# A change to a kernel

A Trainium2 kernel in raw Bass. Each change is traced through the code before it is run; then its result is given, and at the end why.

## The inputs

From the reference program:

~~~python
D_MODEL = 1024
BATCH = 1
SEQ = 256
DEPTH = 1
HEAD_DIM = 64
N_HEADS = D_MODEL // HEAD_DIM
MOBA_HEADS = N_HEADS // 2
DIL_HEADS = N_HEADS - MOBA_HEADS
MOBA_WIDTH = MOBA_HEADS * HEAD_DIM
DIL_WIDTH = DIL_HEADS * HEAD_DIM
MIX_WIDTH = MOBA_WIDTH + DIL_WIDTH
IN_WIDTH = 3 * MIX_WIDTH
MOBA_BLOCK = 256
MOBA_TOPK = 3
MOBA_Q_CHUNK = 32
DIL_PAIRS = ((128, 1), (512, 4), (2048, 16))
DIL_BLOCK = 128
REL_BUCKETS = 32
REL_MAX_EXACT = 16
REL_MAX_DIST = 2048
PEER_HEADS = 8
PEER_N_KEYS = 128
PEER_N_EXPERTS = PEER_N_KEYS * PEER_N_KEYS
PEER_TOPK = 16
PEER_DK = 128
PEER_CHUNK = 128
DEEPNORM_ALPHA = (2 * DEPTH) ** 0.25
DEEPNORM_BETA = (8 * DEPTH) ** -0.25
LN_EPS = 1e-5
NEG_INF = -1e30
kernel_name = "hybrid_moba_dilated_peer_block"
_drawn_inputs = setup_inputs
def setup_inputs(seed: int = 0) -> dict:
    key = jax.random.key(seed)
    ks = jax.random.split(key, 17)
    f32 = jnp.float32
    def nrm(k, shape, s):
        return jax.random.normal(k, shape, f32) * s
    beta = DEEPNORM_BETA
    col_scale = jnp.concatenate([
        jnp.ones((2 * MOBA_WIDTH,), f32), jnp.full((MOBA_WIDTH,), beta, f32),
        jnp.ones((2 * DIL_WIDTH,), f32), jnp.full((DIL_WIDTH,), beta, f32)])
    return {
        "x": nrm(ks[0], (BATCH, SEQ, D_MODEL), 1.0),
        "c": nrm(ks[1], (BATCH, D_MODEL), 1.0),
        "w_ada": nrm(ks[2], (DEPTH, D_MODEL, 6 * D_MODEL), 0.2 * D_MODEL ** -0.5),
        "b_ada": nrm(ks[3], (DEPTH, 6 * D_MODEL), 0.01),
        "w_in": nrm(ks[4], (DEPTH, D_MODEL, IN_WIDTH), D_MODEL ** -0.5) * col_scale,
        "rel_bias": nrm(ks[5], (N_HEADS, REL_BUCKETS), 0.2),
        "gn_moba": 1.0 + nrm(ks[6], (DEPTH, MOBA_WIDTH), 0.02),
        "gn_dil": 1.0 + nrm(ks[7], (DEPTH, DIL_WIDTH), 0.02),
        "w_out": nrm(ks[8], (DEPTH, MIX_WIDTH, D_MODEL), beta * MIX_WIDTH ** -0.5),
        "ln1_g": 1.0 + nrm(ks[9], (DEPTH, D_MODEL), 0.02),
        "ln1_b": nrm(ks[10], (DEPTH, D_MODEL), 0.02),
        "w_q_peer": nrm(ks[11], (DEPTH, D_MODEL, PEER_HEADS * PEER_DK), D_MODEL ** -0.5),
        "sub_keys": nrm(ks[12], (DEPTH, 2, PEER_N_KEYS, PEER_DK // 2), (PEER_DK // 2) ** -0.5),
        "peer_u": nrm(ks[13], (DEPTH, PEER_N_EXPERTS, D_MODEL), beta * D_MODEL ** -0.5),
        "peer_v": nrm(ks[14], (DEPTH, PEER_N_EXPERTS, D_MODEL), beta),
        "ln2_g": 1.0 + nrm(ks[15], (DEPTH, D_MODEL), 0.02),
        "ln2_b": nrm(ks[16], (DEPTH, D_MODEL), 0.02),
    }
def setup_inputs(seed=0):
    import zlib
    import numpy as np
    out = dict(_drawn_inputs(seed))
    spreads = {}
    factors = {'gn_moba': 11.416, 'gn_dil': 12.071, 'ln2_g': 8.351, 'ln2_b': 8.225}
    for name, (base, spread) in spreads.items():
        noise = np.random.default_rng([zlib.crc32(name.encode()), seed]).standard_normal(out[name].shape)
        drawn = base * np.exp(spread * noise) if base else spread * noise
        out[name] = __import__('jax').numpy.asarray(drawn.astype(out[name].dtype))
    for name, factor in factors.items():
        out[name] = (out[name] * factor).astype(out[name].dtype)
    return out
~~~

## The kernel

This version passes the check below. Parts that the changes do not touch are left out, as marked.

~~~python
import math
from contextlib import ExitStack
import numpy as np
import concourse.bass as bass
from concourse import mybir
F32 = mybir.dt.float32
I32 = mybir.dt.int32
U32 = mybir.dt.uint32
ALU = mybir.AluOpType
ACT = mybir.ActivationFunctionType
AX = mybir.AxisListType
P = 128
D = 1024
T = 256
NT = T // P
KC = D // P
HD = 64
NH = 16
CH = 512
BUCKETS = 32
ROW = 384
MASKED = -1e30
ALPHA = 2.0 ** 0.25
EPS = 1e-5
SCALE = HD ** -0.5
PH = 8
NK = 128
TOPK = 16
SLOTS = PH * TOPK
PAIR = 2 * TOPK
TURNS = SLOTS // PAIR
RING = 8
WRING = 4
TAKEN = -3e38
DIAGS = 4
STREAM = [("ada", 0), ("ada", 1), ("ada", 2), ("ada", 3), ("in", 0), ("in", 1), ("ada", 4), ("ada", 5), ("in", 2),
          ("ada", 6), ("in", 3), ("ada", 7), ("in", 4), ("ada", 8), ("ada", 9), ("in", 5), ("ada", 10), ("ada", 11),
          ("out", 0), ("out", 1), ("q", 0), ("q", 1)]
G1, SH2, SC2, G2 = range(4)
UNITS = [(0, 0, 0, 0), (0, 0, 1, 0), (1, 0, 0, 0), (0, 1, 0, 0), (0, 1, 1, 0), (1, 0, 0, 1), (1, 0, 1, 0), (1, 0, 1, 1),
         (1, 1, 0, 0), (1, 1, 0, 1), (1, 1, 1, 0), (1, 1, 1, 1)]
PLAN = (
    [("bias",)] + [("wsum", c) for c in range(4)] + [("modc",), ("qk", 0, 0), ("qk", 0, 1), ("qk", 1, 0), ("qk", 1, 1)]
    + [("wsum", 4), ("wsum", 5)] + [("tflip", j) for j in range(4)]
    + [("modrow", 0), ("modrow", 1), ("S", 0), ("S", 1), ("v", 0, 0), ("wsum", 6), ("Tr", 0), ("Tr", 1), ("modrow", 2),
       ("v", 0, 1), ("PV", 0), ("PV", 1), ("S", 2), ("qk", 2, 0), ("wsum", 7), ("Tr", 2), ("modrow", 3), ("qk", 2, 1),
       ("PV", 2), ("qk", 3, 0), ("wsum", 8), ("modrow", 4), ("qk", 3, 1), ("wsum", 9)]
    + [("tflip", j) for j in range(4, 8)]
    + [("modrow", 5), ("S", 3), ("S", 4), ("v", 1, 0), ("wsum", 10), ("Tr", 3), ("Tr", 4), ("S", 5), ("PV", 3), ("PV", 4),
       ("v", 1, 1), ("modrow", 6), ("ny", 0), ("Tr", 5), ("S", 6), ("yT", 0, 0), ("yT", 0, 1), ("PV", 5), ("Tr", 6), ("S", 7),
       ("wo", 0, 0), ("PV", 6), ("Tr", 7), ("S", 8), ("wsum", 11), ("wo", 0, 1), ("modrow", 7), ("PV", 7), ("ln1a", 0),
       ("Tr", 8), ("S", 9), ("PV", 8), ("rows2",), ("ln1b", 0), ("Tr", 9), ("S", 10), ("PV", 9), ("hT", 0, 0), ("hT", 0, 1),
       ("Tr", 10), ("S", 11), ("q", 0, 0), ("PV", 10), ("Tr", 11), ("s", 0, 0, 0), ("s", 0, 0, 1), ("PV", 11), ("q", 0, 1),
       ("free", 0), ("ny", 1), ("yT", 1, 0), ("yT", 1, 1), ("route", 0), ("wo", 1, 0), ("free", 1), ("wo", 1, 1), ("free", 2),
       ("ln1a", 1), ("q", 0, 2), ("q", 0, 3), ("s", 0, 1, 0), ("s", 0, 1, 1), ("s", 0, 2, 0), ("s", 0, 2, 1), ("s", 0, 3, 0),
       ("s", 0, 3, 1), ("ln1b", 1), ("hT", 1, 0), ("hT", 1, 1), ("dots", 0), ("dots", 1), ("q", 1, 2), ("slots", 0),
       ("slots", 1), ("dots", 2), ("slots", 2), ("dots", 3), ("slots", 3), ("q", 1, 3), ("route", 1), ("q", 1, 0),
       ("q", 1, 1), ("dots", 4), ("slots", 4), ("dots", 5), ("slots", 5)] + [("s", 1, i, z) for i in range(4) for z in range(2)]
# ... lines 59 to 64 left out
CHUNK = {key: n for n, key in enumerate(STREAM)}
STEP_BANKS = 6
NO_FILL = ("ny", "ln1a", "ln1b", "route", "rows2", "madd", "wsum", "free", "dots", "slots")
FILLS = [s for s in PLAN if s[0] not in NO_FILL]
LATE = [("wo", t, n) for t in range(NT) for n in range(2)]
PLACE = {s: (n % STEP_BANKS, n // STEP_BANKS) for n, s in enumerate(s for s in FILLS if s not in LATE)}
PLACE |= {s: (STEP_BANKS + n % 2, n // 2) for n, s in enumerate(LATE)}
def unit_heads(u):
    t, g, par, half = UNITS[u]
    b0, n = (0, 4) if t == 0 else (2 * half, 2)
    return b0, n, 8 * g + 4 * par + b0
class Steps:
    def __init__(self, eng, sem):
        self.eng, self.sem, self.n = eng, sem, 0
    def then(self, ins):
        ins.then_inc(self.sem, 1)
        self.n = self.n + 1
    def settle(self):
        self.eng.wait_ge(self.sem, self.n)
    def settle_here(self, gate):
        self.settle()
        self.eng.sem_inc(gate, 1)
def build(nc, A, out):
    ctx = ExitStack()
    with ctx:
        def sb(name, shape, dt=F32):
            return ctx.enter_context(nc.sbuf_tensor(name, shape, dt))
        def sem(name):
            return ctx.enter_context(nc.semaphore(name))
        ring = sb("ring", [P, RING, 2 * D])
        wring = ring[:].rearrange("p r c -> p (r c)").rearrange("p (w k n) -> p w k n", w=WRING, k=KC)
# ... lines 96 to 99 left out
        hT = hT_yT[:].rearrange("p (k t) -> p k t", k=KC)
# ... lines 101 to 103 left out
        QT = QT_h2T[:].rearrange("p (b t) -> p b t", b=KC)
        h2T = QT_h2T[:].rearrange("p (t k c) -> p t k c", t=NT, k=KC)
        KT_qT = sb("KT_qT", [P, KC * T])
        KT = KT_qT[:].rearrange("p (b t) -> p b t", b=KC)
# ... lines 108 to 118 left out
        acc = sb("acc", [P, 4, CH])
# ... lines 120 to 123 left out
        onehot = probT[0:BUCKETS, 0, 0:ROW]
        maskrow = probT[0:NH, 1, 0:ROW]
        biasrow = prob[0:NH, 0, 0:ROW]
        relT = sb("relT", [BUCKETS, NH])
        consts = sb("consts", [P, 2 * P + TOPK])
        ident, flip, iota = consts[:, 0:P], consts[:, P:2 * P], consts[:, 2 * P:2 * P + TOPK]
        ones = sb("ones", [P, P])
        zeros = sb("zeros", [P, P])
        cin = sb("cin", [P, KC])
        ctanh = sb("ctanh", [P, KC])
        cact = sb("cact", [P, KC])
        badac = sb("badac", [P, 2 * KC])
        modc = sb("modc", [P, 2 * KC])
# ... lines 137 to 153 left out
        pij = sb("pij", [P, 2, TOPK], U32)
        eq = acc[:, 3, :].rearrange("p (z k n) -> p z k n", z=2, k=TOPK)
        eij = sb("eij", [P, 2, TOPK])
        esum = sb("esum", [P, TOPK])
        bdiff = sb("bdiff", [P, TOPK])
        bexp = sb("bexp", [P, TOPK])
        bsum = sb("bsum", [P, 2])
        e_all = sb("e_all", [P, NT * SLOTS], I32)
        g_all = sb("g_all", [P, NT * SLOTS])
        pre = sb("pre", [P, PAIR])
        gel = sb("gel", [P, PAIR])
        idx = sb("idx", [P, 2, TOPK], I32)
        bank = [ctx.enter_context(nc.psum_tensor(f"bank{i}", [P, CH], F32))[:] for i in range(STEP_BANKS)]
        fsum = ctx.enter_context(nc.psum_tensor("fsum", [P, 2, CH], F32))
        bank += [fsum[:, 0, :], fsum[:, 1, :]]
        bank_full = [sem(f"bank_full{i}") for i in range(len(bank))]
        bank_free = [sem(f"bank_free{i}") for i in range(len(bank))]
        w_in = [sem(f"w_in{i}") for i in range(WRING)]
        c_in, bias_in, xT_in, consts_in, x_in, rows_in, ln_in, gnsk_in = (sem(n) for n in (
            "c_in", "bias_in", "xT_in", "consts_in", "x_in", "rows_in", "ln_in", "gnsk_in"))
        wq_in = {"high": sem("wq_high_in"), "low": sem("wq_low_in")}
        biasrow_out, hankel_in = sem("biasrow_out"), sem("hankel_in")
        tanh_ready, cact_ready, hT_ready = sem("tanh_ready"), sem("cact_ready"), sem("hT_ready")
        acc_ready = sem("acc_ready")
        negmax_ready, exp_ready = sem("negmax_ready"), sem("exp_ready")
        sq_ready, y_normed = sem("sq_ready"), sem("y_normed")
        mean_ready, std_ready = sem("mean_ready"), sem("std_ready")
        normed_ready, x1_ready, h2_ready, rows2_ready = sem("normed_ready"), sem("x1_ready"), sem("h2_ready"), sem("rows2_ready")
        set_ready = sem("set_ready")
        dve_step, act_step, pool_step = sem("dve_step"), sem("act_step"), sem("pool_step")
        dve_gate, pool_gate = sem("dve_gate"), sem("pool_gate")
        best_ready, bexp_ready, e_ready = sem("best_ready"), sem("bexp_ready"), sem("e_ready")
        idx_staged = sem("idx_staged")
        slot_in = [sem(f"slot_in{i}") for i in range(RING)]
        slot_free = sem("slot_free")
        dots_ready, gelu_ready, diag_ready = sem("dots_ready"), sem("gelu_ready"), sem("diag_ready")
        f_ready, f_taken, out_ready, out_done = sem("f_ready"), sem("f_taken"), sem("out_ready"), sem("out_done")
        def filled(eng, step):
            b, n = PLACE[step]
            eng.wait_ge(bank_full[b], n + 1)
            return bank[b]
        def freed(step):
            return bank_free[PLACE[step][0]]
        def settle_bank(eng, step):
            b, n = PLACE[step]
            eng.wait_ge(bank_free[b], n + 1)
        def chunk(eng, key):
            n = CHUNK[key]
            eng.wait_ge(w_in[n % WRING], 16 * (n // WRING + 1))
            return wring[:, n % WRING]
        def query_weights(eng, t, i):
            if t == 0 and i < 2:
                return lambda k, w=chunk(eng, ("q", 0)): w[:, k, :]
            part = "low" if i < 2 else "high"
            eng.wait_ge(wq_in[part], 32)
            w = [half.rearrange("p (k n) -> p k n", n=CH) for half in halves[part]]
            return lambda k: w[k // (KC // 2)][:, k % (KC // 2), :]
        def chunk_used(eng, key):
            m, c = key
            if m == "ada":
                eng.wait_ge(acc_ready, c + 1)
            elif m == "in":
                filled(eng, (("qk", 0, 1), ("qk", 1, 1), ("v", 0, 1), ("qk", 2, 1), ("qk", 3, 1), ("v", 1, 1))[c])
            else:
                raise ValueError("nothing follows this chunk")
        block = ctx.enter_context(nc.Block())
        @block.sync
        def _(sp):
            sp.dma_start(cin[:], A["c"]).then_inc(c_in, 16)
            sp.dma_start(badac[:], A["b_ada_c"]).then_inc(c_in, 16)
            for name, dst in (("relT", relT[:]), ("onehot", onehot), ("maskrow", maskrow)):
                sp.dma_start(dst, A[name]).then_inc(bias_in, 16)
            sp.dma_start(consts[:], A["consts"]).then_inc(consts_in, 16)
            def load(n):
                if n >= WRING:
                    chunk_used(sp, STREAM[n - WRING])
                sp.dma_start(wring[:, n % WRING], A["w"][n].rearrange("p (k n) -> p k n", k=KC)).then_inc(w_in[n % WRING], 16)
            load(0)
            load(1)
            load(2)
            load(3)
            sp.dma_start(xT, A["xT"].rearrange("p (k t) -> p k t", k=KC)).then_inc(xT_in, 16)
            load(4)
            load(5)
            settle_bank(sp, ("bias",))
            sp.dma_start(A["scratch"], biasrow).then_inc(biasrow_out, 16)
            sp.wait_ge(biasrow_out, 16)
            shifts = bass.AP(A["scratch"].tensor, 0, [[1, P], [ROW, NH], [1, T]])
            sp.dma_start(hankel, shifts).then_inc(hankel_in, 16)
            for n in range(WRING + 2, len(STREAM) - 1):
                load(n)
                if n == 7:
                    sp.dma_start(mod[:].rearrange("p r c -> p (r c)"), A["b_ada_r"].broadcast_to([P, 4 * D])).then_inc(rows_in, 16)
                if n == 8:
                    sp.dma_start(x[:], A["x"].rearrange("(t p) c -> p t c", p=P)).then_inc(x_in, 16)
                    sp.dma_start(gn[:], A["gn"]).then_inc(gnsk_in, 16)
                    sp.dma_start(skT[:], A["skT"]).then_inc(gnsk_in, 16)
                if n == 13:
                    sp.dma_start(lnw[:].rearrange("p r c -> p (r c)"), A["ln"].broadcast_to([P, 4 * D])).then_inc(ln_in, 16)
            def load_half(part, z):
                n = CHUNK[("q", 1 if part == "high" else 0)]
                sp.dma_start(halves[part][z], A["w"][n, :, 2 * D * z:2 * D * z + 2 * D]).then_inc(wq_in[part], 16)
            settle_bank(sp, ("S", len(UNITS) - 1))
            load_half("high", 0)
            filled(sp, ("yT", 1, 0))
            filled(sp, ("yT", 1, 1))
            load_half("high", 1)
            filled(sp, ("PV", len(UNITS) - 1))
            load_half("low", 0)
            filled(sp, ("wo", 1, 1))
            load_half("low", 1)
            for t in range(NT):
                sp.wait_ge(out_ready, t + 1)
                sp.dma_start(out[0, P * t:P * t + P, :], V_x1[:, t, :]).then_inc(out_done, 16)
            sp.wait_ge(out_done, 16 * NT)
        @block.tensor
        def _(pe):
            def open_bank(step):
                b, n = PLACE[step]
                if n:
                    pe.wait_ge(bank_free[b], n)
                return bank[b], bank_full[b]
            def product(dst, lhs, rhs, n=KC):
                for k in range(n):
                    last = nc.tensor.matmul(dst, lhs(k), rhs(k), start=(k == 0), stop=(k == n - 1))
                return last
            def slot(turn, s, opens=False):
                if opens:
                    for step in LATE[-2:]:
                        settle_bank(pe, step)
                pe.wait_ge(diag_ready, turn * PAIR + (s + 1))
                for n in range(2):
                    last = nc.tensor.matmul(fsum[:, n, :], diag[:, s % DIAGS, :],
                                            ring[:, s % RING, D + CH * n:D + CH * n + CH], start=opens, stop=False)
                last.then_inc(slot_free, 1)
            for step in PLAN:
                kind = step[0]
                if kind == "slots":
                    for s in (2 * step[1], 2 * step[1] + 1):
                        slot(0, s, opens=(s == 0))
                if kind in NO_FILL:
                    continue
                dst, full = open_bank(step)
                if kind == "bias":
                    pe.wait_ge(bias_in, 48)
                    nc.tensor.matmul(dst[0:NH, 0:ROW], relT[:], onehot, start=True, stop=True).then_inc(full, 1)
                elif kind == "modc":
                    pe.wait_ge(set_ready, 1)
                    for c in range(4):
                        pe.wait_ge(acc_ready, c + 1)
                        for j in range(4):
                            last = nc.tensor.matmul(dst[:, 4 * c + j:4 * c + j + 1], acc[:, c, P * j:P * j + P],
                                                    ones[:, 0:1], start=True, stop=True)
                    last.then_inc(full, 1)
                elif kind == "qk":
                    c, i = step[1:]
                    key = ("in", (0, 1, 3, 4)[c])
                    w = chunk(pe, key)
                    pe.wait_ge(hT_ready, 1)
                    for j in range(2):
                        last = product(dst[:, T * j:T * j + T], lambda k: w[:, k, P * (2 * i + j):P * (2 * i + j) + P],
                                       lambda k: hT[:, k, :])
                    last.then_inc(full, 1)
                elif kind == "v":
                    g, t = step[1:]
                    w = chunk(pe, ("in", 2 + 3 * g))
                    product(dst[:], lambda k: hT[:, k, P * t:P * t + P], lambda k: w[:, k, :]).then_inc(full, 1)
                elif kind == "tflip":
                    pe.wait_ge(consts_in, 16)
                    pe.wait_ge(hankel_in, 16)
                    nc.tensor.matmul(dst[:], flip, H_s[:, CH * step[1]:CH * step[1] + CH], start=True, stop=True).then_inc(full, 1)
                elif kind == "modrow":
                    pe.wait_ge(set_ready, 1)
                    pe.wait_ge(acc_ready, step[1] + 5)
                    nc.tensor.matmul(dst[:], ones[:], acc[:, step[1] % 4, :], start=True, stop=True).then_inc(full, 1)
                elif kind == "S":
                    t, g, par, half = UNITS[step[1]]
                    b0, n, _ = unit_heads(step[1])
                    for i in range(2):
# ... lines 333 to 336 left out
                    for j in range(n):
                        last = nc.tensor.matmul(dst[:, keys * j:keys * j + keys], QT[r, 4 * g + b0 + j, P * t:P * t + P],
                                                KT[r, 4 * g + b0 + j, 0:keys], start=True, stop=True)
                    last.then_inc(full, 1)
                elif kind == "Tr":
                    pe.wait_ge(exp_ready, step[1] + 1)
                    pe.wait_ge(consts_in, 16)
                    for j in range(4):
                        last = nc.tensor.transpose(dst[:, P * j:P * j + P], prob[:, step[1] % 2, P * j:P * j + P], ident)
                    last.then_inc(full, 1)
                elif kind == "PV":
                    t, g, par, half = UNITS[step[1]]
# ... lines 349 to 352 left out
                    for j in range(n):
                        c = D // 2 * g + P * (b0 + j) + HD * par
                        for kt in range(t + 1):
                            at = P * ((t + 1) * j + kt)
                            last = nc.tensor.matmul(dst[:, HD * j:HD * j + HD], probT[:, step[1] % 2, at:at + P],
                                                    V_x1[:, kt, c:c + HD], start=(kt == 0), stop=(kt == t))
                    last.then_inc(full, 1)
                elif kind == "yT":
                    t, g = step[1:]
                    pe.wait_ge(y_normed, 2 * t + 2)
                    for j in range(4):
                        last = nc.tensor.transpose(dst[:, P * j:P * j + P], y[:, t, P * (4 * g + j):P * (4 * g + j) + P], ident)
                    last.then_inc(full, 1)
                elif kind == "wo":
                    t, n = step[1:]
                    w = chunk(pe, ("out", n))
                    settle_bank(pe, ("yT", t, 0))
                    settle_bank(pe, ("yT", t, 1))
                    product(dst[:], lambda k: yT[:, t, k, :], lambda k: w[:, k, :]).then_inc(full, 1)
                elif kind == "hT":
                    t, i = step[1:]
                    pe.wait_ge(h2_ready, t + 1)
                    for j in range(4):
                        last = nc.tensor.transpose(dst[:, P * j:P * j + P], h2[:, t, P * (4 * i + j):P * (4 * i + j) + P], ident)
                    last.then_inc(full, 1)
                elif kind == "q":
                    t, i = step[1:]
# ... lines 380 to 382 left out
                    for j in range(2):
                        c = P * (2 * (i % 2) + j)
                        last = product(dst[:, P * j:P * j + P], lambda k: w(k)[:, c:c + P], lambda k: h2T[:, t, k, :])
                    last.then_inc(full, 1)
                elif kind == "s":
                    t, i, z = step[1:]
                    pe.wait_ge(gnsk_in, 32)
                    settle_bank(pe, ("q", t, i))
                    r = slice(HD * z, HD * z + HD)
                    for j in range(2):
                        last = nc.tensor.matmul(dst[:, P * j:P * j + P], qT[r, t, 2 * i + j, :], skT[r, :], start=True, stop=True)
                    last.then_inc(full, 1)
            for t in range(NT):
                if t:
                    pe.wait_ge(f_taken, 2 * t)
                    for n in range(2):
                        nc.tensor.matmul(fsum[:, n, :], zeros[:], prob[:, 0, :], start=True, stop=False)
                with pe.Fori(TURNS * t if t else 1, TURNS * (t + 1)) as turn:
                    for s in range(PAIR):
                        slot(turn, s)
                for n in range(2):
                    last = nc.tensor.matmul(fsum[:, n, 0:1], zeros[:], prob[:, 0, 0:1], start=False, stop=True)
                last.then_inc(f_ready, 1)
        @block.scalar
        def _(act):
            own = Steps(act, act_step)
            act.wait_ge(set_ready, 1)
            act.wait_ge(c_in, 32)
            nc.scalar.activation(ctanh[:], cin[:], ACT.Tanh, scale=0.5).then_inc(tanh_ready, 1)
            def route_exp(head):
                act.wait_ge(best_ready, head + 1)
                nc.scalar.activation(bexp[:], bdiff[:], ACT.Exp, accum_out=bsum[:, 0:1]).then_inc(bexp_ready, 1)
            def gelus(turn, p0, p1):
                for p in range(p0, p1):
                    act.wait_ge(dots_ready, turn * (PAIR // 2) + (p + 1))
                    nc.scalar.activation(gel[:, 2 * p:2 * p + 2], pre[:, 2 * p:2 * p + 2], ACT.Gelu).then_inc(gelu_ready, 1)
            def load_sqrt():
                own.settle()
                own.then(nc.scalar.activation(spare[:], epsc[:], ACT.Sqrt))
            def evacuate(step, dst, src):
                nc.scalar.copy(dst, src).then_inc(freed(step), 1)
            def deviation(i, z):
                load_sqrt()
                act.wait_ge(mean_ready, i + 1)
                own.settle()
                own.then(nc.scalar.activation(junk[:], z, ACT.Square, bias=lnst[:, i, 2:3], accum_out=lnst[:, i, 3:4]))
                own.settle()
                nc.scalar.activation(lnst[:, i, 4:5], lnst[:, i, 3:4], ACT.Sqrt, bias=epsc[:], scale=1.0 / D).then_inc(std_ready, 1)
            for step in PLAN:
                kind = step[0]
# ... lines 433 to 442 left out
                elif kind == "S":
                    t = UNITS[step[1]][0]
                    _, n, _ = unit_heads(step[1])
                    keys = P * (t + 1)
                    act.wait_ge(negmax_ready, step[1] + 1)
                    for j in range(n):
                        part = prob[:, step[1] % 2, keys * j:keys * j + keys]
                        last = nc.scalar.activation(part, part, ACT.Exp, bias=negmax[:, step[1], j:j + 1],
                                                    accum_out=psum_p[:, step[1], j:j + 1])
                    last.then_inc(exp_ready, 1)
                elif kind == "Tr":
                    if step[1] >= 2:
                        b, n = PLACE[("PV", step[1] - 2)]
                        act.wait_ge(bank_full[b], n + 1)
                    evacuate(step, probT[:, step[1] % 2, :], filled(act, step)[:])
                elif kind == "ny":
# ... lines 459 to 483 left out
                elif kind == "free":
                    if step[1] == 0:
                        act.wait_ge(acc_ready, 12)
                        filled(act, ("q", 0, 1))
                        act.sem_inc(slot_free, RING // 2)
# ... lines 489 to 493 left out
            def turn_body(turn, routes):
                gelus(turn, 0, 2)
                if routes:
                    route_exp(2 * turn + 2)
                gelus(turn, 2, 8)
                if routes:
                    route_exp(2 * turn + 3)
                gelus(turn, 8, 16)
            with act.Fori(1, TURNS) as turn:
                turn_body(turn, True)
            deviation(NT, V_x1[:, 0, :])
            with act.Fori(TURNS, NT * TURNS - 1) as turn:
                turn_body(turn, True)
            turn_body(NT * TURNS - 1, False)
            deviation(NT + 1, V_x1[:, 1, :])
        @block.vector
        def _(dve):
            own = Steps(dve, dve_step)
            nc.vector.memset(ones[:], 1.0)
            nc.vector.memset(zeros[:], 0.0)
            nc.vector.memset(epsc[:], EPS).then_inc(set_ready, 1)
            def normalise(i, gate, f, res, z):
                for n in range(2):
                    src, ready, taken = f[n]
                    own.settle()
                    dve.wait_ge(*ready)
                    nc.vector.tensor_tensor(acc[:, n, :], src, gate[:, CH * n:CH * n + CH], ALU.mult).then_inc(taken[0], 1)
                    dve.wait_ge(*taken)
                    own.then(nc.vector.scalar_tensor_tensor(z[:, CH * n:CH * n + CH], res[:, CH * n:CH * n + CH], ALPHA,
                                                            acc[:, n, :], ALU.mult, ALU.add, accum_out=lnst[:, i, n:n + 1]))
                own.settle()
                nc.vector.tensor_scalar(lnst[:, i, 2:3], lnst[:, i, 0:1], lnst[:, i, 1:2], -1.0 / D,
                                        ALU.add, ALU.mult).then_inc(mean_ready, 1)
            def centre(i, z):
                dve.wait_ge(std_ready, i + 1)
                own.then(nc.vector.reciprocal(lnst[:, i, 5:6], lnst[:, i, 4:5]))
                own.settle()
                return nc.vector.tensor_scalar(z, z, lnst[:, i, 2:3], lnst[:, i, 5:6], ALU.add, ALU.mult)
            def dots(turn, t, p0, p1):
                for p in range(p0, p1):
                    for s in (2 * p, 2 * p + 1):
                        r = s % RING
                        dve.wait_ge(slot_in[r], turn * (16 * PAIR // RING) + 16 * (s // RING + 1))
                        last = nc.vector.tensor_tensor_reduce(ring[:, r, 0:D], ring[:, r, 0:D], h2[:, t, :], 1.0, 0.0,
                                                              ALU.mult, ALU.add, pre[:, s:s + 1])
                    last.then_inc(dots_ready, 1)
                    dve.wait_ge(gelu_ready, turn * (PAIR // 2) + (p + 1))
                    for s in (2 * p, 2 * p + 1):
                        dve.wait_ge(slot_free, turn * PAIR + (RING + s - DIAGS + 1))
                        nc.vector.tensor_scalar(diag[:, s % DIAGS, :], ident, gel[:, s:s + 1],
                                                g_all[:, bass.ds(turn * PAIR + s, 1)], ALU.mult, ALU.mult).then_inc(diag_ready, 1)
            def route(turn, both, h):
                def settle():
                    own.settle_here(dve_gate)
# ... lines 548 to 587 left out
                settle()
                own.then(nc.vector.scalar_tensor_tensor(esum[:], eij[:, 0, :], float(NK), eij[:, 1, :], ALU.mult, ALU.add))
                settle()
                at = turn * PAIR + TOPK * h
                here = bass.ds(at, TOPK)
                nc.vector.tensor_copy(e_all[:, here], esum[:]).then_inc(e_ready, 1)
                dve.wait_ge(bexp_ready, turn * 2 + (h + 1))
                own.then(nc.vector.reciprocal(bsum[:, 1:2], bsum[:, 0:1]))
                settle()
                own.then(nc.vector.tensor_scalar(g_all[:, here], bexp[:], bsum[:, 1:2], None, ALU.mult))
                settle()
            for step in PLAN:
                kind = step[0]
                if kind == "bias":
                    dve.wait_ge(bias_in, 48)
                    src = filled(dve, step)
                    nc.vector.tensor_tensor(biasrow, src[0:NH, 0:ROW], maskrow, ALU.add).then_inc(freed(step), 1)
                    dve.wait_ge(tanh_ready, 1)
                    own.then(nc.vector.tensor_scalar(ctanh[:], ctanh[:], 1.0, 0.5, ALU.add, ALU.mult))
                    own.settle()
                    nc.vector.tensor_tensor(cact[:], ctanh[:], cin[:], ALU.mult).then_inc(cact_ready, 1)
                elif kind == "modc":
                    src = filled(dve, step)
                    nc.vector.tensor_tensor(modc[:], src[:, 0:2 * KC], badac[:], ALU.add).then_inc(freed(step), 1)
                    settle_bank(dve, step)
                    own.then(nc.vector.tensor_scalar(modc[:, KC:], modc[:, KC:], 1.0, None, ALU.add))
                    own.settle()
                    dve.wait_ge(xT_in, 16)
                    for k in range(KC):
                        last = nc.vector.tensor_scalar(hT[:, k, :], xT[:, k, :], modc[:, KC + k:KC + k + 1], modc[:, k:k + 1],
                                                       ALU.mult, ALU.add)
                    last.then_inc(hT_ready, 1)
                elif kind == "wsum":
                    c = step[1]
                    w = chunk(dve, ("ada", c))
                    if c >= 4:
                        filled(dve, ("modc",) if c < 8 else ("modrow", c - 8))
                    dve.wait_ge(cact_ready, 1)
                    part = acc[:, c % 4, :]
                    own.then(nc.vector.tensor_scalar(part, w[:, 0, :], cact[:, 0:1], None, ALU.mult))
                    for k in range(1, KC):
                        own.settle()
                        ins = nc.vector.scalar_tensor_tensor(part, w[:, k, :], cact[:, k:k + 1], part, ALU.mult, ALU.add)
                        if k < KC - 1:
                            own.then(ins)
                    ins.then_inc(acc_ready, 1)
                elif kind == "madd":
                    m = step[1]
                    dve.wait_ge(rows_in, 16)
                    src = filled(dve, ("modrow", m))
                    part = mod[:, m // 2, CH * (m % 2):CH * (m % 2) + CH]
                    one = 0.0 if m // 2 == SH2 else 1.0
                    nc.vector.scalar_tensor_tensor(part, src[:], one, part, ALU.add, ALU.add).then_inc(freed(("modrow", m)), 1)
                elif kind == "S":
                    u = step[1]
                    t, g, par, half = UNITS[u]
                    b0, n, j0 = unit_heads(u)
                    keys = P * (t + 1)
# ... lines 646 to 654 left out
                    nc.vector.scalar_tensor_tensor(view, src[:].rearrange("p (j k) -> p j k", j=n), SCALE,
                                                   toep[:, j0:j0 + n, P * (1 - t):T], ALU.mult, ALU.add).then_inc(freed(step), 1)
                    settle_bank(dve, step)
                    nc.vector.tensor_reduce(negmax[:, u, 0:n], view, AX.X, ALU.max, negate=True).then_inc(negmax_ready, 1)
                elif kind == "PV":
                    u = step[1]
# ... lines 661 to 667 left out
                    nc.vector.tensor_tensor(dst, src[:, 0:HD * n].rearrange("p (j c) -> p j c", j=n),
                                            prec[:, u, 0:n].unsqueeze(2).broadcast_to([P, n, HD]), ALU.mult).then_inc(freed(step), 1)
                elif kind == "ny":
                    t = step[1]
# ... lines 672 to 674 left out
                    for g in range(2):
                        half = y[:, t, CH * g:CH * g + CH]
                        nc.vector.tensor_scalar(half, half, ystat[:, t, 2, g:g + 1], None, ALU.mult).then_inc(y_normed, 1)
                elif kind == "yT":
                    t, g = step[1:]
                    dve.wait_ge(gnsk_in, 32)
                    src = filled(dve, step)
                    nc.vector.tensor_tensor(yT[:, t, 4 * g:4 * g + 4, :], src[:].rearrange("p (j c) -> p j c", j=4),
                                            gn[:, 4 * g:4 * g + 4].unsqueeze(2).broadcast_to([P, 4, P]),
                                            ALU.mult).then_inc(freed(step), 1)
                elif kind == "ln1a":
                    t = step[1]
                    dve.wait_ge(x_in, 16)
                    f = [(bank[PLACE[("wo", t, n)][0]][:], (bank_full[PLACE[("wo", t, n)][0]], PLACE[("wo", t, n)][1] + 1),
                          (bank_free[PLACE[("wo", t, n)][0]], PLACE[("wo", t, n)][1] + 1)) for n in range(2)]
                    normalise(t, mod[:, G1, :], f, x[:, t, :], x[:, t, :])
                elif kind == "ln1b":
# ... lines 692 to 696 left out
                    own.settle()
                    nc.vector.tensor_tensor(h2[:, t, :], h2[:, t, :], mod[:, SH2, :], ALU.add).then_inc(h2_ready, 1)
                    dve.wait_ge(h2_ready, t + 1)
                    if t:
# ... lines 701 to 703 left out
                elif kind == "route":
                    head = step[1]
                    dve.wait_ge(consts_in, 16)
                    for z in range(2):
                        settle_bank(dve, ("s", 0, head // 2, z))
# ... lines 709 to 718 left out
            def turn_body(turn, t, routes):
                dots(turn, t, 0, 2)
                if routes:
                    route(turn + 1, scores_of(2 * turn + 2), 0)
                dots(turn, t, 2, 8)
                if routes:
                    route(turn + 1, scores_of(2 * turn + 3), 1)
                dots(turn, t, 8, 16)
            flat = H_s[:].rearrange("p (g z n) -> p g z n", z=2, n=NK)
            def scores_of(head):
                return flat[:, bass.ds(head, 1)].rearrange("p g z n -> p (g z) n")
            def ln2(t):
                f = [(fsum[:, n, :], (f_ready, t + 1), (f_taken, 2 * t + n + 1)) for n in range(2)]
                normalise(NT + t, mod[:, G2, :], f, V_x1[:, t, :], V_x1[:, t, :])
                own.then(centre(NT + t, V_x1[:, t, :]))
                own.settle()
                own.then(nc.vector.tensor_tensor(V_x1[:, t, :], V_x1[:, t, :], lnw[:, 2, :], ALU.mult))
                own.settle()
                nc.vector.tensor_tensor(V_x1[:, t, :], V_x1[:, t, :], lnw[:, 3, :], ALU.add).then_inc(out_ready, 1)
            with dve.Fori(1, TURNS) as turn:
                own.n = turn * (2 * route_steps) + base
# ... lines 740 to 751 left out
        def _(pool):
            own = Steps(pool, pool_step)
            pool.wait_ge(ln_in, 16)
            for m in range(2, 6):
                settle_bank(pool, ("modrow", m))
            filled(pool, ("tflip", 7))
            own.then(nc.gpsimd.tensor_tensor(H_s[:, 0:D], lnw[:, 1, :], mod[:, SC2, :], ALU.mult))
            own.settle()
            own.then(nc.gpsimd.tensor_tensor(mod[:, SH2, :], mod[:, SH2, :], H_s[:, 0:D], ALU.add))
            own.then(nc.gpsimd.tensor_tensor(mod[:, SC2, :], mod[:, SC2, :], lnw[:, 0, :], ALU.mult))
            own.settle()
            pool.sem_inc(rows2_ready, 1)
            pool.wait_ge(normed_ready, 1)
            filled(pool, ("PV", len(UNITS) - 1))
            own.then(nc.gpsimd.tensor_tensor(V_x1[:, 0, :], x[:, 0, :], lnw[:, 0, :], ALU.mult))
            own.settle()
            nc.gpsimd.tensor_tensor(V_x1[:, 0, :], V_x1[:, 0, :], lnw[:, 1, :], ALU.add).then_inc(x1_ready, 1)
            with pool.Fori(0, NT * TURNS) as turn:
                for h in range(2):
                    pool.wait_ge(e_ready, turn * 2 + (h + 1))
                    pool.sem_inc(pool_gate, 1)
                    nc.gpsimd.tensor_copy(idx[:, h, :], e_all[:, bass.ds(turn * PAIR + TOPK * h, TOPK)]).then_inc(idx_staged, 1)
                    pool.wait_ge(idx_staged, turn * 2 + (h + 1))
                    pool.sem_inc(pool_gate, 1)
                    for k in range(TOPK):
                        s = TOPK * h + k
                        r = s % RING
                        pool.wait_ge(slot_free, turn * PAIR + (s + 1))
                        pool.sem_inc(pool_gate, 1)
                        nc.gpsimd.indirect_dma_start(ring[:, r, :], None, A["experts"],
                                                     bass.IndirectOffsetOnAxis(ap=idx[:, h, k:k + 1], axis=0)).then_inc(slot_in[r], 16)
def shape_constants():
    dist = (T - 1) - np.arange(ROW)
    n = np.maximum(dist, 1).astype(np.float32)
    large = BUCKETS // 2 + (np.log(n / 16) / math.log(2048 / 16) * 16).astype(np.int32)
    bucket = np.where(dist < 16, np.maximum(dist, 0), np.minimum(large, BUCKETS - 1))
    onehot = ((np.arange(BUCKETS)[:, None] == bucket) & (dist >= 0)).astype(np.float32)
    times = sum(((dist % d == 0) & (dist >= 0) & (dist <= w)).astype(np.int32) for w, d in ((128, 1), (512, 4), (2048, 16)))
    moba = np.where(dist >= 0, 0.0, MASKED)
    dil = np.where(times > 0, np.log(np.maximum(times, 1)), MASKED)
    maskrow = np.concatenate([np.tile(moba, (NH // 2, 1)), np.tile(dil, (NH // 2, 1))]).astype(np.float32)
    consts = np.concatenate([np.eye(P), np.eye(P)[::-1], np.tile(np.arange(TOPK), (P, 1))], 1).astype(np.float32)
    return onehot, maskrow, consts
def kernel(**inputs):
# ... lines 796 to 798 left out
    def columns(v):
        return v.reshape(-1, P).T
    def chunks(w):
        return w.reshape(KC, P, -1, CH).transpose(2, 1, 0, 3).reshape(-1, P, KC * CH)
    w = {"ada": chunks(a["w_ada"][0]), "in": chunks(a["w_in"][0]), "out": chunks(a["w_out"][0]), "q": chunks(a["w_q_peer"][0])}
    order = [8 * g + 2 * b + par for g in range(2) for par in range(2) for b in range(4)]
    onehot, maskrow, consts = shape_constants()
# ... lines 806 to 820 left out
    feeds, A = {}, {}
    for name, v in arrays.items():
        v = np.ascontiguousarray(v)
        feeds[f"in_{name}"] = v
        A[name] = nc.dram_tensor(f"in_{name}", v.shape, mybir.dt.from_np(v.dtype), kind="ExternalInput").ap()
    A["scratch"] = nc.dram_tensor("scratch", (NH, ROW), F32, kind="Internal").ap()
    out = nc.dram_tensor("out_x", (1, T, D), F32, kind="ExternalOutput").ap()
# ... lines 828 to 831 left out
~~~

## The check

Each version is built for the chip and then run in the instruction-level simulator with its race detector on. The run must end, and the outputs must be finite and agree with the reference within bounds. A version can fail by a data race, a semaphore race, a deadlock, NaN or inf, wrong values, a read of memory that it has not written, or a refusal by the build. The simulator fills memory that was never written with NaN and refuses most reads of bytes that still belong to an earlier tile. The race detector takes semaphore waits and drains, with what follows from them, as order. Queue order serves between TensorE's matmuls and transposes, except in the row-tile case below; on another engine it does not order a compute instruction's write after an earlier compute instruction's read, whatever the distance. It also counts as data races, when nothing orders them, two engines on one PSUM bank and 32-partition quadrant, reads included; two matmuls from different row tiles of one tiling mode into one bank and quadrant; and two Pool instructions in which different Q7 cores both read or both write the same 16 partitions, the cores being counted from each operand's start partition. A wait on an engine's compute instruction covers its earlier compute instructions. Most reads of SBUF or PSUM bytes last written under another tensor's name are refused, padding included.

## Change 1, to the kernel above

~~~diff
--- before.py
+++ after.py
@@ -33,6 +33,7 @@
 WRING = 4
 TAKEN = -3e38
 DIAGS = 4
+DVE_K = 6
 STREAM = [("ada", 0), ("ada", 1), ("ada", 2), ("ada", 3), ("in", 0), ("in", 1), ("ada", 4), ("ada", 5), ("in", 2),
           ("ada", 6), ("in", 3), ("ada", 7), ("in", 4), ("ada", 8), ("ada", 9), ("in", 5), ("ada", 10), ("ada", 11),
           ("out", 0), ("out", 1), ("q", 0), ("q", 1)]
@@ -40,7 +41,7 @@
 UNITS = [(0, 0, 0, 0), (0, 0, 1, 0), (1, 0, 0, 0), (0, 1, 0, 0), (0, 1, 1, 0), (1, 0, 0, 1), (1, 0, 1, 0), (1, 0, 1, 1),
          (1, 1, 0, 0), (1, 1, 0, 1), (1, 1, 1, 0), (1, 1, 1, 1)]
 PLAN = (
-    [("bias",)] + [("wsum", c) for c in range(4)] + [("modc",), ("qk", 0, 0), ("qk", 0, 1), ("qk", 1, 0), ("qk", 1, 1)]
+    [("wsum", 0), ("bias",), ("wsum", 1), ("wsum", 2), ("wsum", 3), ("modc",), ("qk", 0, 0), ("qk", 0, 1), ("qk", 1, 0), ("qk", 1, 1)]
     + [("wsum", 4), ("wsum", 5)] + [("tflip", j) for j in range(4)]
     + [("modrow", 0), ("modrow", 1), ("S", 0), ("S", 1), ("v", 0, 0), ("wsum", 6), ("Tr", 0), ("Tr", 1), ("modrow", 2),
        ("v", 0, 1), ("PV", 0), ("PV", 1), ("S", 2), ("qk", 2, 0), ("wsum", 7), ("Tr", 2), ("modrow", 3), ("qk", 2, 1),
@@ -168,13 +169,14 @@
         bank += [fsum[:, 0, :], fsum[:, 1, :]]
         bank_full = [sem(f"bank_full{i}") for i in range(len(bank))]
         bank_free = [sem(f"bank_free{i}") for i in range(len(bank))]
-        w_in = [sem(f"w_in{i}") for i in range(WRING)]
-        c_in, bias_in, xT_in, consts_in, x_in, rows_in, ln_in, gnsk_in = (sem(n) for n in (
-            "c_in", "bias_in", "xT_in", "consts_in", "x_in", "rows_in", "ln_in", "gnsk_in"))
+        w_in = [[sem(f"w_in{i}_{z}") for z in range(2)] for i in range(WRING)]
+        c_in, badac_in, bias_in, xT_in, consts_in, x_in, rows_in, ln_in, gnsk_in = (sem(n) for n in (
+            "c_in", "badac_in", "bias_in", "xT_in", "consts_in", "x_in", "rows_in", "ln_in", "gnsk_in"))
         wq_in = {"high": sem("wq_high_in"), "low": sem("wq_low_in")}
         biasrow_out, hankel_in = sem("biasrow_out"), sem("hankel_in")
         tanh_ready, cact_ready, hT_ready = sem("tanh_ready"), sem("cact_ready"), sem("hT_ready")
         acc_ready = sem("acc_ready")
+        modc_part = sem("modc_part")
         negmax_ready, exp_ready = sem("negmax_ready"), sem("exp_ready")
         sq_ready, y_normed = sem("sq_ready"), sem("y_normed")
         mean_ready, std_ready = sem("mean_ready"), sem("std_ready")
@@ -197,9 +199,12 @@
         def settle_bank(eng, step):
             b, n = PLACE[step]
             eng.wait_ge(bank_free[b], n + 1)
+        def arrived(eng, n, z):
+            eng.wait_ge(w_in[n % WRING][z], 16 * (n // WRING + 1))
         def chunk(eng, key):
             n = CHUNK[key]
-            eng.wait_ge(w_in[n % WRING], 16 * (n // WRING + 1))
+            arrived(eng, n, 0)
+            arrived(eng, n, 1)
             return wring[:, n % WRING]
         def query_weights(eng, t, i):
             if t == 0 and i < 2:
@@ -212,6 +217,10 @@
             m, c = key
             if m == "ada":
                 eng.wait_ge(acc_ready, c + 1)
+                if c < 3:
+                    eng.wait_ge(modc_part, c + 1)
+                elif c == 3:
+                    filled(eng, ("modc",))
             elif m == "in":
                 filled(eng, (("qk", 0, 1), ("qk", 1, 1), ("v", 0, 1), ("qk", 2, 1), ("qk", 3, 1), ("v", 1, 1))[c])
             else:
@@ -220,16 +229,19 @@
         @block.sync
         def _(sp):
             sp.dma_start(cin[:], A["c"]).then_inc(c_in, 16)
-            sp.dma_start(badac[:], A["b_ada_c"]).then_inc(c_in, 16)
-            for name, dst in (("relT", relT[:]), ("onehot", onehot), ("maskrow", maskrow)):
-                sp.dma_start(dst, A[name]).then_inc(bias_in, 16)
-            sp.dma_start(consts[:], A["consts"]).then_inc(consts_in, 16)
             def load(n):
                 if n >= WRING:
                     chunk_used(sp, STREAM[n - WRING])
-                sp.dma_start(wring[:, n % WRING], A["w"][n].rearrange("p (k n) -> p k n", k=KC)).then_inc(w_in[n % WRING], 16)
+                src = A["w"][n].rearrange("p (k n) -> p k n", k=KC)
+                for z in range(2):
+                    half = slice(KC // 2 * z, KC // 2 * (z + 1))
+                    sp.dma_start(wring[:, n % WRING, half], src[:, half]).then_inc(w_in[n % WRING][z], 16)
             load(0)
+            sp.dma_start(badac[:], A["b_ada_c"]).then_inc(badac_in, 16)
+            for name, dst in (("relT", relT[:]), ("onehot", onehot), ("maskrow", maskrow)):
+                sp.dma_start(dst, A[name]).then_inc(bias_in, 16)
             load(1)
+            sp.dma_start(consts[:], A["consts"]).then_inc(consts_in, 16)
             load(2)
             load(3)
             sp.dma_start(xT, A["xT"].rearrange("p (k t) -> p k t", k=KC)).then_inc(xT_in, 16)
@@ -299,20 +311,31 @@
                     nc.tensor.matmul(dst[0:NH, 0:ROW], relT[:], onehot, start=True, stop=True).then_inc(full, 1)
                 elif kind == "modc":
                     pe.wait_ge(set_ready, 1)
+                    pe.wait_ge(cact_ready, 1)
                     for c in range(4):
-                        pe.wait_ge(acc_ready, c + 1)
+                        w = chunk(pe, ("ada", c))
                         for j in range(4):
-                            last = nc.tensor.matmul(dst[:, 4 * c + j:4 * c + j + 1], acc[:, c, P * j:P * j + P],
-                                                    ones[:, 0:1], start=True, stop=True)
+                            part, to = slice(P * j, P * j + P), dst[:, 4 * c + j:4 * c + j + 1]
+                            for k in range(DVE_K, KC):
+                                last = nc.tensor.matmul(to, w[:, k, part], cact[:, k:k + 1], start=(k == DVE_K), stop=False)
+                            if j == 0:
+                                pe.wait_ge(acc_ready, c + 1)
+                            last = nc.tensor.matmul(to, acc[:, c, part], ones[:, 0:1], start=False, stop=True)
+                        if c < 3:
+                            last.then_inc(modc_part, 1)
                     last.then_inc(full, 1)
                 elif kind == "qk":
                     c, i = step[1:]
                     key = ("in", (0, 1, 3, 4)[c])
-                    w = chunk(pe, key)
+                    n = CHUNK[key]
+                    w = wring[:, n % WRING]
                     pe.wait_ge(hT_ready, 1)
                     for j in range(2):
-                        last = product(dst[:, T * j:T * j + T], lambda k: w[:, k, P * (2 * i + j):P * (2 * i + j) + P],
-                                       lambda k: hT[:, k, :])
+                        for k in range(KC):
+                            if j == 0 and k % (KC // 2) == 0:
+                                arrived(pe, n, 2 * k // KC)
+                            last = nc.tensor.matmul(dst[:, T * j:T * j + T], w[:, k, P * (2 * i + j):P * (2 * i + j) + P],
+                                                    hT[:, k, :], start=(k == 0), stop=(k == KC - 1))
                     last.then_inc(full, 1)
                 elif kind == "v":
                     g, t = step[1:]
@@ -407,7 +430,7 @@
         def _(act):
             own = Steps(act, act_step)
             act.wait_ge(set_ready, 1)
-            act.wait_ge(c_in, 32)
+            act.wait_ge(c_in, 16)
             nc.scalar.activation(ctanh[:], cin[:], ACT.Tanh, scale=0.5).then_inc(tanh_ready, 1)
             def route_exp(head):
                 act.wait_ge(best_ready, head + 1)
@@ -512,6 +535,10 @@
             nc.vector.memset(ones[:], 1.0)
             nc.vector.memset(zeros[:], 0.0)
             nc.vector.memset(epsc[:], EPS).then_inc(set_ready, 1)
+            dve.wait_ge(tanh_ready, 1)
+            own.then(nc.vector.tensor_scalar(ctanh[:], ctanh[:], 1.0, 0.5, ALU.add, ALU.mult))
+            own.settle()
+            nc.vector.tensor_tensor(cact[:], ctanh[:], cin[:], ALU.mult).then_inc(cact_ready, 1)
             def normalise(i, gate, f, res, z):
                 for n in range(2):
                     src, ready, taken = f[n]
@@ -602,11 +629,8 @@
                     dve.wait_ge(bias_in, 48)
                     src = filled(dve, step)
                     nc.vector.tensor_tensor(biasrow, src[0:NH, 0:ROW], maskrow, ALU.add).then_inc(freed(step), 1)
-                    dve.wait_ge(tanh_ready, 1)
-                    own.then(nc.vector.tensor_scalar(ctanh[:], ctanh[:], 1.0, 0.5, ALU.add, ALU.mult))
-                    own.settle()
-                    nc.vector.tensor_tensor(cact[:], ctanh[:], cin[:], ALU.mult).then_inc(cact_ready, 1)
                 elif kind == "modc":
+                    dve.wait_ge(badac_in, 16)
                     src = filled(dve, step)
                     nc.vector.tensor_tensor(modc[:], src[:, 0:2 * KC], badac[:], ALU.add).then_inc(freed(step), 1)
                     settle_bank(dve, step)
@@ -619,16 +643,21 @@
                     last.then_inc(hT_ready, 1)
                 elif kind == "wsum":
                     c = step[1]
-                    w = chunk(dve, ("ada", c))
+                    n = CHUNK[("ada", c)]
+                    w = wring[:, n % WRING]
+                    arrived(dve, n, 0)
                     if c >= 4:
                         filled(dve, ("modc",) if c < 8 else ("modrow", c - 8))
                     dve.wait_ge(cact_ready, 1)
                     part = acc[:, c % 4, :]
                     own.then(nc.vector.tensor_scalar(part, w[:, 0, :], cact[:, 0:1], None, ALU.mult))
-                    for k in range(1, KC):
+                    share = DVE_K if c < 4 else KC
+                    for k in range(1, share):
+                        if k == KC // 2:
+                            arrived(dve, n, 1)
                         own.settle()
                         ins = nc.vector.scalar_tensor_tensor(part, w[:, k, :], cact[:, k:k + 1], part, ALU.mult, ALU.add)
-                        if k < KC - 1:
+                        if k < share - 1:
                             own.then(ins)
                     ins.then_inc(acc_ready, 1)
                 elif kind == "madd":
~~~

### Trace

1. Hunks in order.
- `DVE_K = 6` is added.
- PLAN: `("wsum", 0)` moves ahead of `("bias",)`.
- Semaphores: `w_in` becomes 4 × 2; `badac_in` and `modc_part` are new.
- `arrived` is new, and `chunk` waits on both halves.
- `chunk_used` adds `modc_part` for ada 0–2 and the full modc bank for ada 3.
- SP: `load` issues two half DMAs; badac, bias and consts loads move between loads.
- PE modc: k = 6, 7 come from `w` and `cact`, then the `acc`/`ones` product.
- PE qk: the second half is awaited at k = 4.
- ACT waits `c_in` 16.
- DVE: `cact` is computed in the prelude and removed from the bias step; modc waits `badac_in`; wsum stops at `DVE_K` for c < 4.

2. Bank placement. Does the PLAN swap move any bank? `FILLS` drops every kind in `NO_FILL`, and "wsum" is there. So bias is still fill 0 (bank 0, n = 0) and modc fill 1 (bank 1, n = 0). The lines after PLAN, where "madd" presumably enters, are left out; the swap keeps the length and all other positions.

3. Half loads. z = 0 takes k 0..3 and z = 1 takes k 4..7. Both sides are [128, 4, 512] fp32, and each DMA adds 16 to its own `w_in[slot][z]`. Chunk n needs 16*(n // 4 + 1): 16 for n = 0, 32 for n = 4, 96 for n = 20. Can two loads in flight share one semaphore? `load(4)` waits `acc_ready` ≥ 1, and DVE reaches that increment only after `arrived(dve, 0, 0)` and, at k = 4, `arrived(dve, 0, 1)`; since share = 6, k = 4 is reached. For "in" chunks, PE waited on both halves before the fill that `chunk_used` awaits. So each wait precedes the next increment on its semaphore. The last load, n = 20, follows ada 10 (`STREAM[16]`), whose wsum has share 8 and also awaits both halves. This count closes.

4. Slot reuse against the new PE reads. PE now reads `w[:, 6]` and `w[:, 7]` of chunks 0..3 in modc. Does the overwriting DMA wait for them?
- `load(4)`, ada 0: `modc_part` ≥ 1, attached to the last matmul of c = 0.
- `load(5)`, ada 1: ≥ 2.
- `load(6)`, ada 2: ≥ 3.
- `load(7)`, ada 3: `filled(eng, ("modc",))`, `bank_full[1]` ≥ 1, incremented by the last matmul of c = 3.
The increments sit on the matmuls themselves; the Trainium skill's PSUM page says such an update fires on completion, and its TensorE page that matmuls complete in program order. Slot 0's k = 6, 7 reads are therefore finished before the DMA. The later expert gathers into the same ring wait on `slot_free`, fed by ACT after `acc_ready` 12, which lies beyond DVE's wait on modc in wsum 4. Closed by `eng.wait_ge(modc_part, c + 1)` for ada 0–2 and `filled(eng, ("modc",))` for ada 3.

5. Does that wait create a cycle? SP issues loads 0–3, badac, bias data, consts and xT, all before `load(4)`. PE: bias waits `bias_in` 48, then modc needs chunks 0..3, `cact_ready` and `acc_ready` 1..4. DVE: prelude, wsum 0 (chunk 0), bias (`bias_in`, bank 0 from PE), wsum 1–3, modc (`badac_in`, `xT_in`). None of these needs chunk 4. PE's bias does not need DVE's wsum. Then `settle_bank(sp, ("bias",))` after `load(5)` is met by DVE's bias step, which follows only wsum 0. `load(7)` waits for modc full; `load(8)` waits for qk(0,1), which needs chunk 4 and `hT_ready`; the loads ahead of 8 do not depend on qk. DVE's wsum 4 needs chunk 6, issued after `modc_part` 3. No cycle.

6. Prelude. ACT waits `set_ready` then `c_in` 16; only the cin DMA increments `c_in` now. DVE sets `set_ready` before waiting `tanh_ready`, so neither blocks the other. `ctanh` is rewritten after `tanh_ready`; `own.settle()` separates it from the product; cin's arrival follows through ACT's wait. `cact` is finished before any reader: DVE wsum waits `cact_ready` 1 and PE modc does too. `cact` is not rewritten afterwards in the printed lines.

7. PSUM accumulation in modc. Sixteen column groups share bank 1. Does a later start spoil an earlier column? Group (c, j) runs k = 6 with start, k = 7, then acc with stop, before the next group starts. The PSUM page says a first matmul clears bits, not data, over the bank and quadrants written; earlier columns are complete, so their data stays. Inside one group no other start intervenes, so k = 7 and acc add. DVE reads only after `bank_full[1]`, so no bank collision. Each group's destination is [128, 1], moving operand [128, 1], stationary [128, 128], as the earlier acc products were.

8. Values. DVE's `acc[:, c]` holds w·cact for k 0..5; the ones column sums it over partitions. PE adds k 6 and 7 directly, the sum over p of `w[p,k,col]*cact[p,k]`. All eight k appear once. For c ≥ 4 share = KC, so modrow, which uses only acc, still has all eight.

9. DVE wsum detail. For c < 4: tensor_scalar for k = 0 and k = 1..4 count in `own` (5); k = 5 increments `acc_ready`. `ins` is always the last k. Each read-modify-write of `part` follows `own.settle()`. Does the changed step total matter later? The loop sets `own.n = turn * (2 * route_steps) + base`; `base` is formed in lines left out and cannot be checked. A base taken from the running count would follow the change.
Rewriting acc: wsum 4 waits modc full, so PE's reads of `acc[:, 0]` are over.

10. qk. `2 * k // KC` gives 0 at k = 0 and 1 at k = 4, both under j = 0, for i = 0 and again i = 1. Every read of k 4..7 follows the second wait, on the same queue. The local `n` is used only in this branch; others rebind it.

11. badac and bias data. `badac_in` 16 is awaited before badac is read. `bias_in` still sums three DMAs to 48 and is awaited by PE and DVE. `consts_in` is awaited by its printed readers. Six semaphores are added to about seventy, under the 256 on the core, of which some are reserved. SBUF does not grow.

12. Forecast. The riskiest access is PE's new read of ring chunks 0..3, closed by `modc_part` and the modc bank wait in `chunk_used`. The next is the shared-bank accumulation, closed by strictly sequential groups. The remaining uncertainty is in left-out lines, chiefly `base`. The version is expected to pass.

Verdict before the run: it passes the check (chance of passing: 90 in 100).

### Result

The version passed the check.

## Why change 1 passed

A near version deadlocked:

~~~text
DeadlockException: Deadlock detected!
simulate(): machine quiescent with 22 timeline(s) still parked — deadlock:
  The program has branches, so an instruction said to be still to come may never run.
  Core 0: SP is stuck at I-85 (DMACopy, kernel.py:236): modc_part (Sem141) is 3 and must be >= 4. Everything found on this core that adds to it has run; PE I-195 (Matmult, kernel.py:
~~~

From that version to this one:

~~~diff
--- before.py
+++ after.py
@@ -218,6 +218,8 @@
             if m == "ada":
                 eng.wait_ge(acc_ready, c + 1)
-                if c < 4:
+                if c < 3:
                     eng.wait_ge(modc_part, c + 1)
+                elif c == 3:
+                    filled(eng, ("modc",))
             elif m == "in":
                 filled(eng, (("qk", 0, 1), ("qk", 1, 1), ("v", 0, 1), ("qk", 2, 1), ("qk", 3, 1), ("v", 1, 1))[c])
~~~

SP reuses ring slots 0 to 3 for chunks 4 to 7 while PE now reads `w[:, 6]` and `w[:, 7]` of chunks 0 to 3. `acc_ready` covers only DVE's k 0 to 5, so `chunk_used` must also wait for PE, and each of those waits must have an increment that meets it.

In the modc branch `if c < 3: last.then_inc(modc_part, 1)` raises `modc_part` to 3 at most. The last matmul for c = 3 increments `full` (`bank_full[1]`) instead. The passing code matches this: `if c < 3` waits for `modc_part` 1, 2 and 3, and `elif c == 3: filled(eng, ("modc",))` waits for the bank's increment. Each increment sits on a matmul. The PSUM page of the Trainium skill says that such an update fires on completion, and the TensorE page that matmuls complete in program order, so the reads have ended.

The near version waited on `modc_part` for `c < 4`. Before `load(7)` it asked for 4, which is the message's "modc_part (Sem141) is 3 and must be >= 4". Every increment that the run found on that core had already run, so SP stopped there. The deciding rule comes from the code: three increments cannot meet a wait for four.

On a chip. No chip run of this version is shown, and a pass in the simulator leaves that open.

The trace in hindsight. The forecast was right. Step 4 decided it: it paired `load(4)`, `load(5)` and `load(6)` with `modc_part` 1, 2 and 3, and `load(7)` with `bank_full[1]`. Step 5 found that these waits close no cycle, and step 7 that sequential groups share bank 1 safely. Recounted: `modc_part` ends at 3, `STREAM[16]` is ada 10, chunk 20 needs 96, and `own` takes 5 steps for c < 4. Step 9 left `base` open because the lines that form it are left out. The pass shows no harm from it in this run; the lines themselves remain unseen.

To carry over. When a new engine starts reading a ring slot, pair the refill's wait for each chunk with the increment that follows that read. Check the last chunk apart where its final instruction increments a different semaphore.
